# A change to a kernel

A Trainium2 kernel in Tile. Each change is traced through the code before it is run; then its result is given, and at the end why.

## The inputs

From the reference program:

~~~python
D_MODEL = 1024
BATCH = 1
SEQ = 512
DEPTH = 2
GRID_W = 64
CTX_LEN = 256
N_EVEN = (DEPTH + 1) // 2
N_ODD = DEPTH // 2
HEAD_DIM_A = 64
E_A = D_MODEL
HEADS_A = E_A // HEAD_DIM_A
E_B = D_MODEL
LORA_W = 64
LORA_A = 64
SHORT_CONV = 3
E_C = 2 * D_MODEL
CONF_CONV = 31
PROJ_EVEN = 4 * E_A + 4 * E_B
EVEN_SPLITS = [E_A, 2 * E_A, 3 * E_A, 4 * E_A, 4 * E_A + E_B, 4 * E_A + 2 * E_B, 4 * E_A + 3 * E_B]
RMS_EPS = 1e-6
LN_EPS = 1e-5
GN_EPS = 64e-5
kernel_name = "hybrid_rwkv7_shortconv_conformer_dit"
_drawn_inputs = setup_inputs
def setup_inputs(seed: int = 0) -> dict:
    key = jax.random.key(seed)
    ks = iter(jax.random.split(key, 40))
    nrm = lambda shape, s: jax.random.normal(next(ks), shape, jnp.float32) * s
    uni = lambda shape, lo, hi: jax.random.uniform(next(ks), shape, jnp.float32, lo, hi)
    D = D_MODEL
    return {
        "x": nrm((BATCH, SEQ, D), 1.0),
        "c": nrm((BATCH, D), 1.0),
        "ctx": nrm((BATCH, CTX_LEN, D), 1.0),
        "c_ctx": nrm((D,), 1.0),
        "mod_w": nrm((DEPTH, D, 3 * D), 0.5 * D ** -0.5),
        "mod_b": nrm((DEPTH, 3 * D), 0.01),
        "g_pre": 1.0 + nrm((DEPTH, D), 0.02),
        "g_post": 1.0 + nrm((DEPTH, D), 0.02),
        "ev_w_in": nrm((N_EVEN, D, PROJ_EVEN), D ** -0.5),
        "ev_w_out": nrm((N_EVEN, E_A + E_B, D), (E_A + E_B) ** -0.5),
        "ev_mu_rkv": uni((N_EVEN, 3, E_A), 0.0, 1.0),
        "ev_mu_wa": uni((N_EVEN, 2, D), 0.0, 1.0),
        "ev_w0": uni((N_EVEN, 2, E_A), -6.0, -0.5),
        "ev_w1": nrm((N_EVEN, 2, D, LORA_W), D ** -0.5),
        "ev_w2": nrm((N_EVEN, 2, LORA_W, E_A), 0.5 * LORA_W ** -0.5),
        "ev_a0": nrm((N_EVEN, 2, E_A), 0.1),
        "ev_a1": nrm((N_EVEN, 2, D, LORA_A), D ** -0.5),
        "ev_a2": nrm((N_EVEN, 2, LORA_A, E_A), 0.5 * LORA_A ** -0.5),
        "ev_k_k": 0.85 + nrm((N_EVEN, E_A), 0.05),
        "ev_k_a": 1.0 + nrm((N_EVEN, E_A), 0.05),
        "ev_r_k": nrm((N_EVEN, 2, HEADS_A, HEAD_DIM_A), 0.1),
        "ev_lnx_w": 1.0 + nrm((N_EVEN, E_A), 0.02),
        "ev_lnx_b": nrm((N_EVEN, E_A), 0.01),
        "ev_sc_w": nrm((N_EVEN, SHORT_CONV, E_B), SHORT_CONV ** -0.5),
        "od_w_in": nrm((N_ODD, D, 3 * E_C), D ** -0.5),
        "od_dw_w": nrm((N_ODD, CONF_CONV, E_C), CONF_CONV ** -0.5),
        "od_dw_b": nrm((N_ODD, E_C), 0.01),
        "od_ln_w": 1.0 + nrm((N_ODD, E_C), 0.02),
        "od_ln_b": nrm((N_ODD, E_C), 0.01),
        "od_w_out": nrm((N_ODD, E_C, D), E_C ** -0.5),
    }
def setup_inputs(seed=0):
    import zlib
    import numpy as np
    out = dict(_drawn_inputs(seed))
    spreads = {}
    factors = {'mod_b': 3.266,
     'g_pre': 3.867,
     'g_post': 6.965,
     'ev_mu_wa': 3.896,
     'ev_w1': 6.425,
     'ev_w2': 6.448,
     'ev_a0': 7.632,
     'ev_k_k': 22.088,
     'ev_k_a': 2.817,
     'ev_lnx_w': 200.0,
     'ev_lnx_b': 200.0,
     'od_dw_b': 8.0,
     'od_ln_w': 133.541,
     'od_ln_b': 200.0,
     'ctx': 3.237,
     'c_ctx': 7.036}
    for name, (base, spread) in spreads.items():
        noise = np.random.default_rng([zlib.crc32(name.encode()), seed]).standard_normal(out[name].shape)
        drawn = base * np.exp(spread * noise) if base else spread * noise
        out[name] = __import__('jax').numpy.asarray(drawn.astype(out[name].dtype))
    for name, factor in factors.items():
        out[name] = (out[name] * factor).astype(out[name].dtype)
    return out
~~~

## The kernel

This version passes the check below. Parts that the changes do not touch are left out, as marked.

~~~python
import math
from contextlib import ExitStack
import concourse.bass as bass
import concourse.tile as tile
from concourse import mybir
from concourse._compat import with_exitstack
F32 = mybir.dt.float32
F32R = mybir.dt.float32r
AF = mybir.ActivationFunctionType
ALU = mybir.AluOpType
PSUM = bass.MemoryType.PSUM
DRAM = bass.MemoryType.DRAM
P = 128
D = 1024
KT = 8
SEQ = 512
CTX = 256
TOK = CTX + SEQ
NPAIR = 8
CH = 64
NCTX = CTX // CH
NLAT = SEQ // CH
# ... lines 23 to 26 left out
KAPPA = math.exp(-0.5)
# ... lines 28 to 36 left out
def kernel_body(ctx: ExitStack, tc: tile.TileContext, I: dict, out: bass.AP):
    nc = tc.nc
    V, S, G, T = nc.vector, nc.scalar, nc.gpsimd, nc.tensor
    def mm(o, lhsT, rhs, start, stop):
        T.matmul(o, lhsT, rhs, start=start, stop=stop)
    def mm3(o, ah, al, bh, bl, start, stop):
        T.matmul(o, ah, bh, start=start, stop=False)
        T.matmul(o, ah, bl, start=False, stop=False)
        T.matmul(o, al, bh, start=False, stop=stop)
    cp = ctx.enter_context(tc.tile_pool(name="cp", bufs=1))
    dp = ctx.enter_context(tc.tile_pool(name="dp", bufs=1, space=DRAM))
    def const(name, shape, dt=F32):
# ... lines 49 to 55 stand in the diff
    epsr = const("epsr", [P, 3])
    G.memset(ones, 1.0)
    G.memset(epsr[:, 0:1], RMS_EPS)
    G.memset(epsr[:, 1:2], LN_EPS)
# ... lines 60 to 66 stand in the diff
        "g_pre0": I["g_pre"][0], "mod_b0": I["mod_b"][0], "c": I["c"][0], "c_ctx": I["c_ctx"],
        "mu_wa": I["ev_mu_wa"][0], "mu_rkv": I["ev_mu_rkv"][0], "w0": I["ev_w0"][0],
        "a0": I["ev_a0"][0], "k_k": I["ev_k_k"][0], "k_a": I["ev_k_a"][0], "r_k": I["ev_r_k"][0],
        "lnx_w": I["ev_lnx_w"][0], "lnx_b": I["ev_lnx_b"][0], "sc_w": I["ev_sc_w"][0],
        "mod_b1": I["mod_b"][1], "g_pre1": I["g_pre"][1], "g_post": I["g_post"],
        "ln_w": I["od_ln_w"][0], "ln_b": I["od_ln_b"][0],
# ... lines 73 to 78 left out
        for nm, n in grp:
            colpos[nm] = (gi, off, n)
            off += n
    def col(nm, j, n=1):
        gi, off, _ = colpos[nm]
        return colt[gi][:, off + j : off + j + n]
    s2 = const("s2", [P, KT, 2])
# ... lines 86 to 88 left out
    modc1 = const("modc1", [P, 24])
    gsc1 = const("gsc1", [P, 8])
    tanhT = const("tanhT", [P, TOK])
    xaT = const("xaT", [P, TOK])
    ysp = dp.tile([16, P, SEQ], F32, tag="ysp", name="ysp")
    w_in = I["ev_w_in"][0]
    with ExitStack() as l0:
        hpool = l0.enter_context(tc.tile_pool(name="hpool", bufs=1))
# ... lines 97 to 108 stand in the diff
            for j in range(2):
                nc.sync.dma_start(tokt[:, j, :], I["ctx"][0, j * P : (j + 1) * P, :])
            for j in range(4):
                nc.sync.dma_start(tokt[:, 2 + j, :], I["x"][0, j * P : (j + 1) * P, :])
            for gi, grp in enumerate((COLS_A, COLS_B, COLS_C)):
                rows = sp.tile([P, P], F32, tag=f"rows{gi}", name=f"rows{gi}")
                n_all = 0
                for nm, n in grp:
                    src = colsrc[nm]
                    while len(src.shape) > 1:
                        src = src.flatten() if False else src.rearrange(
                            "a b -> (a b)" if len(src.shape) == 2 else "a b c -> (a b c)")
                    nc.scalar.dma_start(rows[n_all : n_all + n, :], src.rearrange("(a b) -> a b", b=P))
                    n_all += n
                pt = ps_at(f"rowsT{gi}")
                T.transpose(pt[:, :n_all], rows[:n_all, :], ident[:n_all, :n_all])
# ... lines 125 to 136 stand in the diff
                                   in1=col("g_pre0", 0, 8).unsqueeze(2).to_broadcast([P, 8, 2]),
                                   op0=ALU.add, op1=ALU.mult)
            ss = sp.tile([P, 6], F32, tag="ss", name="ss")
            junk = sp.tile([P, D], F32, tag="junk", name="junk")
            for j in range(6):
                S.activation(junk, tokt[:, j, :], AF.Square, accum_out=ss[:, j : j + 1])
            rs = sp.tile([P, 6], F32, tag="rs", name="rs")
            S.activation(rs, ss, AF.Sqrt, bias=epsr[:, 0:1], scale=1.0 / D)
# ... lines 145 to 157 left out
            for z in range(2):
                nc.scalar.dma_start(w1c[:, :, z, :], I["ev_w1"][0, z].rearrange("(k p) r -> p k r", p=P))
                nc.scalar.dma_start(a1c[:, :, z, :], I["ev_a1"][0, z].rearrange("(k p) r -> p k r", p=P))
            pwl, pal = ps_mm("pwl"), ps_mm("pal")
            pwc = ps_at("pwc")
            for kt in range(KT):
                hp = sp2.tile([P, 772], F32, tag="hp", name=f"hp{kt}")
                for c0 in (0, 257, 771):
                    G.memset(hp[:, c0 : c0 + (2 if c0 == 257 else 1)], 0.0)
                for (z, o0, n, d0) in ((1, 0, CTX, 1), (0, CTX, SEQ, 259)):
# ... lines 168 to 176 stand in the diff
                for (zi, nm, w, pl) in ((0, "w", w1c, pwl), (1, "a", a1c, pal)):
                    xw = sp2.tile([P, 770], F32, tag="xw" + nm, name=f"xw{nm}{kt}")
                    V.scalar_tensor_tensor(out=xw, in0=dh, scalar=col("mu_wa", zi * 8 + kt), in1=hp[:, 1:771],
                                           op0=ALU.mult, op1=ALU.add)
                    lhs = w[:, kt].rearrange("p a b -> p (a b)")
                    mm(pl, lhs, xw[:, 258:770], kt == 0, kt == KT - 1)
                    mm(pwc[:, zi * CTX : (zi + 1) * CTX], lhs, xw[:, 0:CTX], kt == 0 and zi == 0, kt == KT - 1 and zi == 1)
            S.activation(tanhT[:, 0:CTX], pwc[:, 0:CTX], AF.Tanh)
# ... lines 185 to 308 stand in the diff
                    V.tensor_scalar(out=bon, in0=kd, scalar1=col("r_k", p), scalar2=None, op0=ALU.mult)
                elif lat:
# ... lines 311 to 338 stand in the diff
                        pav = pa[:, : 4 * wdt].rearrange("p (c x) -> p c x", x=wdt)
# ... lines 340 to 365 stand in the diff
            G.memset(X.rearrange("p s t -> p (s t)")[:, 0:1024:33], 1.0)
            for i in range(30, 0, -1):
                m = 31 - i
                tv = tmp[:, : i * m].rearrange("p (a b) -> p a b", b=m)
# ... lines 370 to 530 stand in the diff
            return lp.tile(shape, dt, tag=name, name=name)
        gg = big("gg", [P, 2, D])
        h1h = big("h1h", [P, KT, SEQ], F32R)
        h1l = big("h1l", [P, KT, SEQ], F32R)
        x1d = dp.tile([4, P, D], F32, tag="x1d", name="x1d")
        def w2k(name, dt=F32R):
            return lp.tile([P, 512], dt, tag="w2k", name=name, bufs=40)
        def split(src, name):
            raw = lp.tile([P, 512], F32, tag="raw", name=name + "r", bufs=6)
            dst = raw if len(src.shape) == 2 else raw.rearrange("p (k c) -> p k c", c=src.shape[2])
# ... lines 541 to 545 left out
        with ExitStack() as mo:
            mps = mo.enter_context(tc.tile_pool(name="mps", bufs=1, space=PSUM))
            mp1 = mps.tile([P, 32], F32, tag="mp1", name="mp1")
            for kt in range(KT):
                for q in range(4):
                    mw = lp.tile([P, D], F32, tag="xr", name=f"mw1_{kt}{q}", bufs=8)
                    src = I["mod_w"][0, :, 2048:3072] if q == 0 else I["mod_w"][1, :, (q - 1) * D : q * D]
# ... lines 553 to 563 left out
            for j in range(4):
                pg = mps.tile([P, 512], F32, tag="pg", name=f"pgb{j}", bufs=2)
# ... lines 566 to 606 left out
        cps = l1.enter_context(tc.tile_pool(name="cps", bufs=1, space=PSUM))
# ... lines 608 to 697 left out
        for j in range(16):
# ... lines 699 to 701 left out
            for half in range(2):
                wh, wl = split(src[:, 4 * half : 4 * half + 4, :], f"wz{j}{half}")
                for k in range(4):
                    kt = 4 * half + k
# ... lines 706 to 715 left out
        for mp_ in range(2):
            acc = [[pm_(f"f{mp_}{i}{n}") for n in range(2)] for i in range(2)]
            for j in range(16):
                yh, yl = ys[j]
                for n in range(2):
                    wh, wl = split(w2[j * P : (j + 1) * P, n * 512 : n * 512 + 512], f"wf{mp_}{j}{n}")
# ... lines 722 to 730 left out
def _consts():
    import numpy as np
    f = np.float32
    ident = np.eye(P, dtype=f)
    blk = np.zeros((P, P), f)
# ... lines 736 to 740 left out
    for half in range(2):
# ... lines 742 to 748 left out
    scm = np.ones((P, NLAT * 66), f)
# ... lines 750 to 764 left out
        fwd[r + 1], ker[r + 1] = xr, gi - gr
        fwd[r + 2], ker[r + 2] = xi, gr + gi
        inv[:, r] = yr + yi
        inv[:, r + 1] = yi
        inv[:, r + 2] = -yr
# ... lines 770 to 776 stand in the diff
        "ev_mu_wa", "ev_w0", "ev_w1", "ev_w2", "ev_a0", "ev_a1", "ev_a2", "ev_k_k", "ev_k_a", "ev_r_k",
        "ev_lnx_w", "ev_lnx_b", "ev_sc_w", "od_w_in", "od_dw_w", "od_dw_b", "od_ln_w", "od_ln_b", "od_w_out"]
def kernel(**inputs):
    import numpy as _np
    import concourse.bacc as _bacc
# ... lines 782 to 797 left out
~~~

## The check

Each version is built for the chip and then run in the instruction-level simulator with its race detector on. The run must end, and the outputs must be finite and agree with the reference within bounds. A version can fail by a data race, a semaphore race, a deadlock, NaN or inf, wrong values, a read of memory that it has not written, or a refusal by the build. The simulator fills memory that was never written with NaN and refuses most reads of bytes that still belong to an earlier tile. Tile gives a tile its slot at its first write; tiles of one tag take their slots in the order in which the code first writes them, while other ready work may be reordered; a deadlock over slots is found when the kernel is built.

## Change 1, to the kernel above

~~~diff
--- before.py
+++ after.py
@@ -49,7 +49,7 @@
         return cp.tile(shape, dt, tag=name, name=name)
     ident = const("ident", [P, P])
     blk = const("blk", [P, P])
-    blkm = const("blkm", [P, P])
+    ctr = const("ctr", [P, P])
     maskE = const("maskE", [P, 2, P])
     scm = const("scm", [P, NLAT * 66])
     ones = const("ones", [P, P])
@@ -60,7 +60,7 @@
     G.memset(epsr[:, 2:3], GN_EPS)
     nc.sync.dma_start(ident, I["ident"])
     nc.scalar.dma_start(blk, I["blk"])
-    nc.scalar.dma_start(blkm, I["blkm"])
+    nc.scalar.dma_start(ctr, I["ctr"])
     nc.scalar.dma_start(maskE, I["maskE"])
     nc.scalar.dma_start(scm, I["scm"])
     colsrc = {
@@ -97,12 +97,12 @@
         wp = l0.enter_context(tc.tile_pool(name="wp", bufs=2))
         ps = l0.enter_context(tc.tile_pool(name="ps", bufs=1, space=PSUM))
         def ps_mm(name):
-            return ps.tile([P, 512], F32, tag="mm", name=name, bufs=3)
+            return ps.tile([P, 512], F32, tag="mm", name=name, bufs=2)
         def ps_at(name):
             return ps.tile([P, 512], F32, tag="at", name=name, bufs=2)
-        hh = hpool.tile([P, KT, TOK], F32R, tag="hh", name="hh")
-        hl = hpool.tile([P, KT, TOK], F32R, tag="hl", name="hl")
-        with ExitStack() as st:
+        hlat = tuple(hpool.tile([P, KT, SEQ], F32R, tag=t, name=t) for t in ("hlh", "hll"))
+        def start(hch, hcl):
+            st = ExitStack()
             sp = st.enter_context(tc.tile_pool(name="sp", bufs=1))
             sp2 = st.enter_context(tc.tile_pool(name="sp2", bufs=2))
             tokt = sp.tile([P, 6, D], F32, tag="tokt", name="tokt")
@@ -125,12 +125,14 @@
                 V.tensor_copy(colt[gi], pt[:, :n_all])
             S.activation(s2[:, :, 0], col("c", 0, 8), AF.Silu)
             S.activation(s2[:, :, 1], col("c_ctx", 0, 8), AF.Silu)
-            mp = ps.tile([P, 16, 2], F32, tag="uh", name="mp")
+            mp = ps.tile([P, 16, 2], F32, tag="zo", name="mp", bufs=2)
             for kt in range(KT):
-                mw = sp2.tile([P, 2048], F32, tag="mw", name=f"mw{kt}", bufs=3)
-                nc.gpsimd.dma_start(mw, I["mod_w"][0, kt * P : (kt + 1) * P, 0:2048])
-                for j in range(16):
-                    mm(mp[:, j, :], mw[:, j * P : (j + 1) * P], s2[:, kt, :], kt == 0 and j == 0, kt == KT - 1 and j == 15)
+                for q in range(2):
+                    mw = sp2.tile([P, D], F32, tag="mw", name=f"mw{kt}{q}", bufs=5)
+                    nc.gpsimd.dma_start(mw, I["mod_w"][0, kt * P : (kt + 1) * P, q * D : (q + 1) * D])
+                    for j in range(8):
+                        mm(mp[:, 8 * q + j, :], mw[:, j * P : (j + 1) * P], s2[:, kt, :],
+                           kt == 0 and q == 0 and j == 0, kt == KT - 1 and q == 1 and j == 7)
             V.tensor_tensor(out=modc0, in0=mp, in1=col("mod_b0", 0, 16).unsqueeze(2).to_broadcast([P, 16, 2]),
                             op=ALU.add)
             V.scalar_tensor_tensor(out=gsc0, in0=modc0[:, 8:16, :], scalar=1.0,
@@ -168,9 +170,9 @@
                     V.tensor_scalar(out=hp[:, d0 : d0 + n], in0=xT[:, kt, o0 : o0 + n],
                                     scalar1=gsc0[:, kt, z : z + 1], scalar2=modc0[:, kt, z : z + 1],
                                     op0=ALU.mult, op1=ALU.add)
-                    S.copy(hh[:, kt, o0 : o0 + n], hp[:, d0 : d0 + n])
-                    V.tensor_tensor(out=hl[:, kt, o0 : o0 + n], in0=hp[:, d0 : d0 + n], in1=hh[:, kt, o0 : o0 + n],
-                                    op=ALU.subtract)
+                    dh_, dl_ = (hch, hcl) if z else hlat
+                    S.copy(dh_[:, kt, :], hp[:, d0 : d0 + n])
+                    V.tensor_tensor(out=dl_[:, kt, :], in0=hp[:, d0 : d0 + n], in1=dh_[:, kt, :], op=ALU.subtract)
                 dh = sp2.tile([P, 770], F32, tag="dh", name=f"dh{kt}")
                 G.tensor_tensor(out=dh, in0=hp[:, 0:770], in1=hp[:, 2:772], op=ALU.add)
                 V.scalar_tensor_tensor(out=dh, in0=dh, scalar=0.5, in1=hp[:, 1:771], op0=ALU.mult, op1=ALU.subtract)
@@ -185,124 +187,129 @@
             S.activation(tanhT[:, CTX:], pwl, AF.Tanh)
             S.copy(xaT[:, 0:CTX], pwc[:, CTX : 2 * CTX])
             S.copy(xaT[:, CTX:], pal)
-        wk = l0.enter_context(tc.tile_pool(name="wk", bufs=1))
-        def persist(name, shape):
-            return wk.tile(shape, F32, tag=name, name=name)
-        raw = persist("raw", [P, SEQ + 2])
-        cx = persist("cx", [P, NLAT, 66])
-        sg = persist("sg", [P, NLAT, 66])
-        Nt = persist("Nt", [P, 32, 32])
-        TT = persist("TT", [P, 32, 64])
-        H0 = persist("H0", [P, NPAIR, 2, P])
-        omu = persist("omu", [P, 24])
-        hmu = persist("hmu", [P, 24])
-        oka = persist("oka", [P, 8])
-        G.memset(raw[:, 0:1], 0.0)
+            st.close()
+        cvp = l0.enter_context(tc.tile_pool(name="cvp", bufs=1))
+        cx = cvp.tile([P, NLAT, 66], F32, tag="cx", name="cx")
+        H0 = cvp.tile([P, NPAIR, 2, P], F32, tag="H0", name="H0")
+        omu = cvp.tile([P, 24], F32, tag="omu", name="omu")
+        hmu = cvp.tile([P, 24], F32, tag="hmu", name="hmu")
+        hka = cvp.tile([P, 8], F32, tag="hka", name="hka")
+        oka = cvp.tile([P, 8], F32, tag="oka", name="oka")
+        hcol = cvp.tile([P, 80], F32, tag="hcol", name="hcol")
         G.memset(cx[:, :, 0:66:65], 0.0)
-        G.memset(sg[:, :, 0:66:65], 0.0)
-        G.memset(Nt, 0.0)
-        G.memset(TT, 0.0)
-        uh = ps.tile([P, 512], F32, tag="uh", name="uh", bufs=1)
-        V.memset(uh, 0.0)
+        uhs = [ps.tile([P, 512], F32, tag=f"uh{i}", name=f"uh{i}") for i in range(2)]
+        for u in uhs:
+            V.memset(u, 0.0)
         V.tensor_scalar(out=omu, in0=col("mu_rkv", 0, 24), scalar1=-1.0, scalar2=1.0, op0=ALU.mult, op1=ALU.add)
         V.tensor_scalar(out=hmu, in0=col("mu_rkv", 0, 24), scalar1=0.5, scalar2=None, op0=ALU.mult)
-        V.tensor_scalar(out=oka, in0=col("k_a", 0, 8), scalar1=-1.0, scalar2=1.0, op0=ALU.mult, op1=ALU.add)
+        V.tensor_scalar(out=hka, in0=col("k_a", 0, 8), scalar1=0.5, scalar2=None, op0=ALU.mult)
+        V.tensor_scalar(out=oka, in0=hka, scalar1=-1.0, scalar2=1.0, op0=ALU.mult, op1=ALU.add)
+        half = {}
+        ho = 0
+        for nmh, nh in (("w0", 16), ("a0", 16), ("lnx_w", 8), ("lnx_b", 8), ("sc_w", 24)):
+            V.tensor_scalar(out=hcol[:, ho : ho + nh], in0=col(nmh, 0, nh), scalar1=0.5, scalar2=None, op0=ALU.mult)
+            half[nmh] = ho
+            ho += nh
+        def hc(nmh, j):
+            return hcol[:, half[nmh] + j : half[nmh] + j + 1]
+        env = {}
         def load_w(cb, name):
-            wr = wp.tile([P, KT, P], F32, tag="wr", name="wr" + name, bufs=2)
-            nc.sync.dma_start(wr, w_in[:, cb * P : (cb + 1) * P].rearrange("(k p) c -> p k c", p=P))
-            wh = wp.tile([P, KT, P], F32R, tag="wh", name="wh" + name)
-            wl = wp.tile([P, KT, P], F32R, tag="wl", name="wl" + name)
-            S.copy(wh, wr)
-            V.tensor_tensor(out=wl, in0=wr, in1=wh, op=ALU.subtract)
-            return wh, wl
-        def proj(w, o, t0, n):
+            hv = []
+            for b in range(2):
+                wr = wp.tile([P, 4, P], F32, tag="wr", name=f"wr{name}{b}", bufs=4)
+                nc.sync.dma_start(wr, w_in[b * 512 : b * 512 + 512, cb * P : (cb + 1) * P].rearrange(
+                    "(k p) c -> p k c", p=P))
+                wh = wp.tile([P, 4, P], F32R, tag="wh", name=f"wh{name}{b}", bufs=3)
+                wl = wp.tile([P, 4, P], F32R, tag="wl", name=f"wl{name}{b}", bufs=3)
+                S.copy(wh, wr)
+                V.tensor_tensor(out=wl, in0=wr, in1=wh, op=ALU.subtract)
+                hv.append((wh, wl))
+            return hv
+        def proj(w, o, h, n):
             for kt in range(KT):
-                mm3(o, w[0][:, kt, :], w[1][:, kt, :], hh[:, kt, t0 : t0 + n], hl[:, kt, t0 : t0 + n],
-                    kt == 0, kt == KT - 1)
-        def tl(tag, name, n=SEQ, bufs=1):
-            return wk.tile([P, SEQ], F32, tag=tag, name=name, bufs=bufs)[:, :n]
+                wh, wl = w[kt // 4]
+                mm3(o, wh[:, kt % 4, :], wl[:, kt % 4, :], h[0][:, kt, :], h[1][:, kt, :], kt == 0, kt == KT - 1)
         def ch3(t):
             return t.rearrange("p (c x) -> p c x", x=CH)
-        def shifted(p, which, nm, t0, n):
+        def tl(tag, name, n, bufs=1):
+            return env["wk"].tile([P, env["n"]], F32, tag=tag, name=name, bufs=bufs)[:, :n]
+        def shifted(p, which, nm, n):
             w = load_w(which * 8 + p, nm)
             pl = ps_mm("p" + nm)[:, :n]
-            proj(w, pl, t0, n)
+            proj(w, pl, env["h"], n)
             j = which * 8 + p
             res = tl("rkv"[which] + "_", nm, n)
-            sh = tl("tmp", "sh" + nm, n, 4)
+            sh = tl("tmp", "sh" + nm, n, 3)
+            raw = env["raw"]
             S.copy(raw[:, 1 : n + 1], pl)
-            G.memset(raw[:, n + 1 : n + 2], 0.0)
             S.activation(res, pl, AF.Copy, scale=omu[:, j : j + 1])
             G.tensor_tensor(out=sh, in0=raw[:, 0:n], in1=raw[:, 2 : n + 2], op=ALU.add)
             V.scalar_tensor_tensor(out=res, in0=sh, scalar=hmu[:, j : j + 1], in1=res, op0=ALU.mult, op1=ALU.add)
             return res
-        def rnorm(src, n, floor, bias, name):
-            c = tl("tmp", "rnc" + name, n, 4)
-            V.transpose(c, src)
-            nb = n // 32
-            q = wk.tile([P, SEQ // 32], F32, tag="rnq", name="rnq" + name, bufs=2)
-            cv = c.rearrange("p (a b) -> p a b", b=32)[:, :, 0]
-            if bias is None:
-                S.activation(q[:, :nb], cv, AF.Sqrt)
-                V.tensor_scalar(out=q[:, :nb], in0=q[:, :nb], scalar1=floor, scalar2=None, op0=ALU.max)
-            else:
-                S.activation(q[:, :nb], cv, AF.Sqrt, bias=bias)
-            V.reciprocal(q[:, :nb], q[:, :nb])
-            r = tl("tmp", "rr" + name, n, 4)
-            V.transpose(r.rearrange("p (a b) -> p a b", b=32), q[:, :nb].unsqueeze(2).to_broadcast([P, nb, 32]))
-            return r
-        def prep(p, lat):
-            st = {"lat": lat}
+        def prep(p, lat, q0):
+            wk = env["wk"]
             t0, n, nch = (CTX, SEQ, NLAT) if lat else (0, CTX, NCTX)
             nm = ("l" if lat else "c") + str(p)
             wdt = P if lat else CH
+            nq = 2 * nch
+            st = {"lat": lat, "nm": nm, "p": p, "nch": nch, "q0": q0}
             lw = wk.tile([P, 2, P], F32, tag="lw", name="lw" + nm, bufs=2)
             for z in range(2):
                 nc.scalar.dma_start(lw[64 * z : 64 * z + 64, 0, :], I["ev_w2"][0, z, :, p * P : (p + 1) * P])
                 nc.scalar.dma_start(lw[64 * z : 64 * z + 64, 1, :], I["ev_a2"][0, z, :, p * P : (p + 1) * P])
-            k_ = shifted(p, 1, "k" + nm, t0, n)
-            v_ = shifted(p, 2, "v" + nm, t0, n)
-            r_ = shifted(p, 0, "r" + nm, t0, n) if lat else None
-            sq = tl("tmp", "sq" + nm, n, 4)
+            k_ = shifted(p, 1, "k" + nm, n)
+            v_ = shifted(p, 2, "v" + nm, n)
+            r_ = shifted(p, 0, "r" + nm, n) if lat else None
+            sq = tl("tmp", "sq" + nm, n, 3)
             S.activation(sq, k_, AF.Square, scale=col("k_k", p))
             pl = ps_at("ss" + nm)[:, :n]
             mm(pl, blk, sq, True, True)
-            rk = rnorm(pl, n, 1e-12, None, "k" + nm)
+            ct = tl("tmp", "rnc" + nm, n, 3)
+            V.transpose(ct, pl)
+            nb = n // 32
+            rq = wk.tile([P, nb], F32, tag="rnq", name="rnq" + nm, bufs=2)
+            S.activation(rq, ct.rearrange("p (a b) -> p a b", b=32)[:, :, 0], AF.Sqrt)
+            V.tensor_scalar(out=rq, in0=rq, scalar1=1e-12, scalar2=None, op0=ALU.max)
+            V.reciprocal(rq, rq)
+            rk = tl("tmp", "rr" + nm, n, 3)
+            V.transpose(rk.rearrange("p (a b) -> p a b", b=32), rq.unsqueeze(2).to_broadcast([P, nb, 32]))
             kk = tl("kk", "kk" + nm, n)
             V.scalar_tensor_tensor(out=kk, in0=k_, scalar=col("k_k", p), in1=rk, op0=ALU.mult, op1=ALU.mult)
-            UV = wk.tile([P, NLAT, P], F32, tag="UV", name="UV" + nm)
+            UV = wk.tile([P, nch, P], F32, tag="UV", name="UV" + nm, bufs=env["nb"])
             for g in range(nch // 4):
                 pv = ps_at(f"pv{nm}{g}")
                 for c in range(4):
-                    mm(pv[64:128, c * P : (c + 1) * P], v_[:, (4 * g + c) * CH : (4 * g + c + 1) * CH], ident, True, True)
+                    mm(pv[64:128, c * P : (c + 1) * P], v_[:, (4 * g + c) * CH : (4 * g + c + 1) * CH], ctr, True, True)
                 S.copy(UV[64:128, 4 * g : 4 * g + 4, :], pv[64:128].rearrange("p (c x) -> p c x", x=P))
-            st["UV"] = UV
-            st["PC"], st["AR"], st["BKt"], st["E"] = [], [], [], {}
-            st["N12"] = wk.tile([P, 2 * NLAT, 32], F32, tag="N12", name="N12" + nm)
+            E = wk.tile([P, 2, nq, wdt], F32, tag="E", name="E" + nm, bufs=env["nb"])
+            st["UV"], st["E"] = UV, E
+            st["PC"], st["AR"], st["BKt"] = [], [], []
             if lat:
-                bon = tl("bon", "bon" + nm)
+                bon = tl("bon", "bon" + nm, n, 2)
             for z in range(2):
                 rows = slice(64 * z, 64 * z + 64)
                 ts = slice(t0, t0 + n)
+                sg = env["sg"]
                 pl = ps_at(f"lw{nm}{z}")[:, :n]
                 mm(pl, lw[rows, 0, :], tanhT[rows, ts], True, True)
-                S.activation(sg[:, :nch, 1:65], ch3(pl), AF.Sigmoid, bias=col("w0", z * 8 + p))
+                S.activation(sg[:, :, 1:65], ch3(pl), AF.Tanh, bias=hc("w0", z * 8 + p), scale=0.5)
+                V.tensor_scalar(out=sg[:, :, 1:65], in0=sg[:, :, 1:65], scalar1=1.0, scalar2=None, op0=ALU.add)
                 pl = ps_at(f"la{nm}{z}")[:, :n]
                 mm(pl, lw[rows, 1, :], xaT[rows, ts], True, True)
-                a = tl(f"a{z}", f"a{nm}{z}", n)
-                S.activation(a, pl, AF.Sigmoid, bias=col("a0", z * 8 + p))
-                cum = wk.tile([P, NLAT, 66], F32, tag="P", name=f"P{nm}{z}")[:, :nch, :]
+                a = tl("a", f"a{nm}{z}", n, 1)
+                S.activation(a, pl, AF.Tanh, bias=hc("a0", z * 8 + p), scale=0.5)
+                cum = wk.tile([P, nch, 66], F32, tag="P", name=f"P{nm}{z}")
                 cumf = cum.rearrange("p c x -> p (c x)")
-                sgf = sg[:, :nch, :].rearrange("p c x -> p (c x)")
+                sgf = sg.rearrange("p c x -> p (c x)")
                 V.tensor_tensor_scan(cumf, scm[:, : nch * 66], sgf if z == 0 else sgf[:, ::-1], 0.0, ALU.mult, ALU.add)
-                iP = ch3(tl("tmp", f"iP{nm}{z}", n, 4))
-                S.activation(iP, cum[:, :, 1:65], AF.Exp, scale=KAPPA)
-                S.activation(cum, cum, AF.Exp, scale=-KAPPA)
-                PC = wk.tile([P, NLAT], F32, tag=f"PC{z}", name=f"PC{nm}{z}", bufs=2)
-                G.tensor_copy(PC[:, :nch], cum[:, :, 64])
+                iP = ch3(tl("tmp", f"iP{nm}{z}", n, 3))
+                S.activation(iP, cum[:, :, 1:65], AF.Exp, scale=0.5 * KAPPA)
+                S.activation(cum, cum, AF.Exp, scale=-0.5 * KAPPA)
+                PC = wk.tile([P, nch], F32, tag=f"PC{z}", name=f"PC{nm}{z}", bufs=2 * env["nb"])
+                G.tensor_copy(PC, cum[:, :, 64])
                 st["PC"].append(PC)
                 kd = tl("kd", f"kd{nm}{z}", n)
-                V.tensor_scalar(out=kd, in0=a, scalar1=col("k_a", p), scalar2=oka[:, p : p + 1],
+                V.tensor_scalar(out=kd, in0=a, scalar1=hka[:, p : p + 1], scalar2=oka[:, p : p + 1],
                                 op0=ALU.mult, op1=ALU.add)
                 V.tensor_tensor(out=kd, in0=kd, in1=k_, op=ALU.mult)
                 if lat and z == 0:
@@ -311,28 +318,25 @@
                     V.scalar_tensor_tensor(out=bon, in0=kd, scalar=col("r_k", 8 + p), in1=bon,
                                            op0=ALU.mult, op1=ALU.add)
                     V.tensor_tensor(out=bon, in0=bon, in1=r_, op=ALU.mult)
-                V.tensor_tensor(out=a, in0=a, in1=kk, op=ALU.mult)
-                AR = wk.tile([P, NLAT, P], F32, tag=f"AR{z}", name=f"AR{nm}{z}")
-                BK = wk.tile([P, NLAT, P], F32, tag="BK", name=f"BK{nm}{z}")
-                kka, ba, kdc = ch3(kk), ch3(a), ch3(kd)
-                Pr = cum
-                iPr = iP
+                V.scalar_tensor_tensor(out=a, in0=a, scalar=1.0, in1=kk, op0=ALU.add, op1=ALU.mult)
+                AR = wk.tile([P, nch, wdt], F32, tag="AR", name=f"AR{nm}{z}", bufs=3 if lat else 8)
+                BK = wk.tile([P, nch, P], F32, tag="BK", name=f"BK{nm}{z}")
+                kka, ba, kdc, Pr, iPr = ch3(kk), ch3(a), ch3(kd), cum, iP
                 if z:
                     Pr, iPr = Pr[:, ::-1, :], iP[:, ::-1, :]
                     kka, ba = kka[:, :, ::-1], ba[:, :, ::-1]
-                V.scalar_tensor_tensor(out=AR[:, :nch, 0:CH], in0=kka, scalar=-1.0, in1=Pr[:, :, 0:CH],
+                V.scalar_tensor_tensor(out=AR[:, :, 0:CH], in0=kka, scalar=-1.0, in1=Pr[:, :, 0:CH],
                                        op0=ALU.mult, op1=ALU.mult)
                 if lat:
                     Pi = Pr[:, :, 1:65]
                     V.tensor_tensor(out=AR[:, :, CH:], in0=ch3(r_), in1=Pi[:, :, ::-1] if z else Pi, op=ALU.mult)
-                V.tensor_tensor(out=BK[:, :nch, 0:CH], in0=ba, in1=iPr, op=ALU.mult)
-                V.tensor_tensor(out=BK[:, :nch, CH:], in0=kdc, in1=iPr[:, :, ::-1] if z else iPr, op=ALU.mult)
+                V.scalar_tensor_tensor(out=BK[:, :, 0:CH], in0=ba, scalar=0.5, in1=iPr, op0=ALU.mult, op1=ALU.mult)
+                V.tensor_tensor(out=BK[:, :, CH:], in0=kdc, in1=iPr[:, :, ::-1] if z else iPr, op=ALU.mult)
                 st["AR"].append(AR)
-                BKt = wk.tile([P, NLAT, P], F32, tag=f"BKt{z}", name=f"BKt{nm}{z}")
+                BKt = wk.tile([P, nch, P], F32, tag="BKt", name=f"BKt{nm}{z}", bufs=3 if lat else 8)
                 st["BKt"].append(BKt)
                 for g in range(nch // 4):
-                    E = wk.tile([P, 2, 4, P], F32, tag=f"E{z}{g}", name=f"E{nm}{z}{g}")
-                    st["E"][z, g] = E
+                    u0 = z * nch + 4 * g
                     for h in range(2):
                         hs = slice(64 * h, 64 * h + 64)
                         pa = ps_at(f"pa{nm}{z}{g}{h}")
@@ -340,26 +344,27 @@
                         for c in range(4):
                             cc = 4 * g + c
                             mm(pav[:, c, :], BK[hs, cc, :], AR[hs, cc, 0:wdt], True, True)
-                        V.tensor_tensor(out=E[:, h, :, 0:wdt], in0=pav,
+                        V.tensor_tensor(out=E[:, h, u0 : u0 + 4, :], in0=pav,
                                         in1=maskE[:, z : z + 1, 0:wdt].to_broadcast([P, 4, wdt]), op=ALU.mult)
-                        q0 = z * nch + 4 * g
-                        for b in range(2):
-                            S.copy(Nt[64 * h + 32 * b : 64 * h + 32 * b + 32, q0 : q0 + 4, :],
-                                   E[32 * b : 32 * b + 32, h, :, 32 * b : 32 * b + 32])
-                        G.tensor_copy(st["N12"][64 * h : 64 * h + 32, q0 : q0 + 4, :], E[0:32, h, :, 32:64])
                 for g in range(nch // 4):
                     pb = ps_at(f"pb{nm}{z}{g}")
                     for c in range(4):
                         T.transpose(pb[:, c * P : (c + 1) * P], BK[:, 4 * g + c, :], ident)
                     S.copy(BKt[:, 4 * g : 4 * g + 4, :], pb.rearrange("p (c x) -> p c x", x=P))
+            Nt = env["Nt"]
+            for h in range(2):
+                for b in range(2):
+                    bs = slice(32 * b, 32 * b + 32)
+                    S.copy(Nt[64 * h + 32 * b : 64 * h + 32 * b + 32, q0 : q0 + nq, :], E[bs, h, :, bs])
             if lat:
                 pb = ps_at("pbon" + nm)
                 mm(pb, blk, bon, True, True)
-                V.tensor_tensor(out=bon, in0=pb, in1=v_, op=ALU.mult)
+                V.scalar_tensor_tensor(out=bon, in0=pb, scalar=0.5, in1=v_, op0=ALU.mult, op1=ALU.mult)
                 st["bv"] = bon
-            solve(nm, nch, st)
             return st
-        def solve(nm, nch, st):
+        def solve(sts):
+            wk, Nt = env["wk"], env["Nt"]
+            nm = sts[0]["nm"]
             X = wk.tile([P, 32, 32], F32, tag="X", name="X" + nm)
             V.transpose(X.rearrange("p s t -> p t s"), Nt.rearrange("p q t -> p t q"))
             tmp = wk.tile([P, 256], F32, tag="xtmp", name="xtmp" + nm)
@@ -370,161 +375,195 @@
                 G.tensor_tensor(out=tv, in0=X[:, :i, i : i + 1].to_broadcast([P, i, m]),
                                 in1=X[:, i : i + 1, i + 1 :].to_broadcast([P, i, m]), op=ALU.mult)
                 G.tensor_tensor(out=X[:, :i, i + 1 :], in0=X[:, :i, i + 1 :], in1=tv, op=ALU.add)
-            V.transpose(TT[:, :, 32:64].rearrange("p q t -> p t q"), X.rearrange("p s t -> p t s"))
-            V.transpose(Nt.rearrange("p q s -> p s q"), X)
-            N12 = st["N12"]
-            nq = 2 * nch
-            for h in range(2):
-                r1 = slice(64 * h, 64 * h + 32)
-                V.tensor_copy(TT[r1, 0:nq, 0:32], TT[r1, 0:nq, 32:64])
-            pg = ps_at("pg" + nm)
-            for h in range(2):
-                r1, r2 = slice(64 * h, 64 * h + 32), slice(64 * h + 32, 64 * h + 64)
-                for q in range(nq):
-                    mm(pg[r2, q * 32 : q * 32 + 32], N12[r1, q, :], Nt[r1, q, :], True, True)
-                S.copy(N12[r2, 0:nq, :], pg[r2, : nq * 32].rearrange("p (c x) -> p c x", x=32))
-            px = ps_at("px" + nm)
-            for h in range(2):
-                r1, r2 = slice(64 * h, 64 * h + 32), slice(64 * h + 32, 64 * h + 64)
-                for q in range(nq):
-                    mm(px[r1, q * 32 : q * 32 + 32], N12[r2, q, :], TT[r2, q, 32:64], True, True)
-                S.copy(TT[r1, 0:nq, 32:64], px[r1, : nq * 32].rearrange("p (c x) -> p c x", x=32))
-            V.tensor_copy(TT[0:64, 16 : 16 + nq, :], TT[64:128, 0:nq, :])
+            R1 = Nt
+            R2 = wk.tile([P, 32, 32], F32, tag="R2", name="R2" + nm)
+            V.transpose(R1.rearrange("p q t -> p t q"), X.rearrange("p s t -> p t s"))
+            V.transpose(R2.rearrange("p q s -> p s q"), X)
+            for st in sts:
+                E, nch, q0, nmp = st["E"], st["nch"], st["q0"], st["nm"]
+                nq = 2 * nch
+                N12 = wk.tile([P, nq, 32], F32, tag="N12", name="N12" + nmp)
+                Gs = N12
+                G.tensor_copy(N12[64:96], E[0:32, 1, :, 32:64])
+                for h in range(2):
+                    for b in range(2):
+                        src = R1[64 * h + 32 * b : 64 * h + 32 * b + 32, q0 : q0 + nq, :]
+                        bs = slice(32 * b, 32 * b + 32)
+                        V.tensor_copy(E[bs, h, :, bs], src)
+                pg = ps_at("pg" + nmp)
+                px = ps_at("px" + nmp)
+                for h in range(2):
+                    r1, r2 = slice(64 * h, 64 * h + 32), slice(64 * h + 32, 64 * h + 64)
+                    for q in range(nq):
+                        lh = N12[64:96, q, :] if h else E[0:32, 0, q, 32:64]
+                        mm(pg[r2, q * 32 : q * 32 + 32], lh, R2[r1, q0 + q, :], True, True)
+                    S.copy(Gs[r2], pg[r2, : nq * 32].rearrange("p (c x) -> p c x", x=32))
+                for h in range(2):
+                    r1, r2 = slice(64 * h, 64 * h + 32), slice(64 * h + 32, 64 * h + 64)
+                    for q in range(nq):
+                        mm(px[r1, q * 32 : q * 32 + 32], Gs[r2, q, :], R1[r2, q0 + q, :], True, True)
+                    S.copy(E[0:32, h, :, 32:64], px[r1, : nq * 32].rearrange("p (c x) -> p c x", x=32))
         def two(t, ca, cb):
             lo, hi = min(ca, cb), max(ca, cb)
             return t[:, lo : hi + 1 : hi - lo, :]
-        def chain(p, st):
-            lat = st["lat"]
-            nch = NLAT if lat else NCTX
-            nm = ("l" if lat else "c") + str(p)
+        def scale_H(st, H, i):
+            t = env["wk"].tile([P, 2, P], F32, tag="HP", name=f"HP{st['nm']}_{i}", bufs=env["nh"])
+            for z in range(2):
+                V.tensor_scalar(out=t[:, z, :], in0=H[:, z, :], scalar1=st["PC"][z][:, i : i + 1], scalar2=None,
+                                op0=ALU.mult)
+            return t
+        def chain_step(st, i):
+            wk = env["wk"]
+            lat, nch, nm, p = st["lat"], st["nch"], st["nm"], st["p"]
             UV, E, BKt, AR, PC = st["UV"], st["E"], st["BKt"], st["AR"], st["PC"]
             W = P if lat else CH
-            if lat:
-                Osb = wk.tile([P, NLAT, P], F32, tag="Osb", name=f"Osb{p}")
-            def scale_H(H, i):
-                t = wk.tile([P, 2, P], F32, tag="HP", name=f"HP{nm}_{i}", bufs=2)
-                for z in range(2):
-                    G.tensor_scalar(out=t[:, z, :], in0=H[:, z, :], scalar1=PC[z][:, i : i + 1], scalar2=None,
-                                    op0=ALU.mult)
-                return t
-            H = H0[:, p] if lat else None
-            HP = scale_H(H, 0) if lat else None
-            for i in range(nch):
-                cs = (i, nch - 1 - i)
-                zo = ps.tile([P, 2, P], F32, tag="zo", name=f"zo{nm}_{i}", bufs=2)
+            uh = uhs[p % 2]
+            if i == 0:
+                st["H"] = H0[:, p] if lat else None
+                st["HP"] = scale_H(st, st["H"], 0) if lat else None
+                if lat:
+                    st["O"] = wk.tile([P, NLAT, P], F32, tag="Osb", name=f"Osb{p}")
+            H, HP = st["H"], st["HP"]
+            cs = (i, nch - 1 - i)
+            zo = ps.tile([P, 2, P], F32, tag="zo", name=f"zo{nm}_{i}", bufs=2)
+            for z in range(2):
+                c = cs[z]
+                if H is not None:
+                    mm(zo[0:W, z, :], AR[z][:, c, 0:W], H[:, z, :], z == 0, False)
+                for h in range(2):
+                    mm(zo[0:64, z, 64 * h : 64 * h + 64], E[64:128, h, z * nch + c, 0:CH],
+                       UV[64:128, c, 64 * h : 64 * h + 64], H is None and z == 0 and h == 0, z == 1 and h == 1)
+            Zs = wk.tile([64, 2, P], F32, tag="Zs", name=f"Zs{nm}_{i}", bufs=2)
+            V.tensor_copy(Zs, zo[0:64])
+            for z in range(2):
+                for h in range(2):
+                    mm(uh[0:64, z * P + 64 * h : z * P + 64 * h + 64], E[0:64, h, z * nch + cs[z], 0:CH],
+                       Zs[:, z, 64 * h : 64 * h + 64], True, True)
+            uv = uh[0:64, 0:256].rearrange("p (z x) -> p z x", x=P)
+            if cs[1] < cs[0]:
+                uv = uv[:, ::-1, :]
+            S.copy(two(UV[0:64], *cs), uv)
+            if not lat or i < nch - 1:
                 for z in range(2):
                     c = cs[z]
-                    if H is not None:
-                        mm(zo[0:W, z, :], AR[z][:, c, 0:W], H[:, z, :], z == 0, False)
                     for h in range(2):
-                        mm(zo[0:64, z, 64 * h : 64 * h + 64], E[z, c // 4][64:128, h, c % 4, 0:CH],
-                           UV[64:128, c, 64 * h : 64 * h + 64], H is None and z == 0 and h == 0, z == 1 and h == 1)
-                Zs = wk.tile([64, 2, P], F32, tag="Zs", name=f"Zs{nm}_{i}", bufs=2)
-                V.tensor_copy(Zs, zo[0:64])
+                        hs = slice(64 * h, 64 * h + 64)
+                        o = 256 + z * P + 64 * h
+                        mm(uh[hs, o : o + 64], BKt[z][:, c, hs], UV[:, c, hs], True, True)
+                if not lat and i == nch - 1:
+                    Hn = H0[:, p]
+                else:
+                    Hn = wk.tile([P, 2, P], F32, tag="H", name=f"H{nm}_{i}", bufs=env["nh"])
                 for z in range(2):
-                    q = z * nch + cs[z]
+                    pc = PC[z][:, i : i + 1]
+                    src = uh[:, 256 + z * P : 256 + (z + 1) * P]
+                    if H is None:
+                        V.tensor_scalar(out=Hn[:, z, :], in0=src, scalar1=pc, scalar2=None, op0=ALU.mult)
+                    else:
+                        V.scalar_tensor_tensor(out=Hn[:, z, :], in0=src, scalar=pc, in1=HP[:, z, :],
+                                               op0=ALU.mult, op1=ALU.add)
+                st["H"] = Hn
+                if i < nch - (2 if lat else 1):
+                    st["HP"] = scale_H(st, Hn, i + 1)
+            if lat:
+                for z in range(2):
+                    c = cs[z]
                     for h in range(2):
-                        mm(uh[0:64, z * P + 64 * h : z * P + 64 * h + 64], TT[0:64, 16 * h + q, :],
-                           Zs[:, z, 64 * h : 64 * h + 64], True, True)
-                uv = uh[0:64, 0:256].rearrange("p (z x) -> p z x", x=P)
+                        hs = slice(64 * h, 64 * h + 64)
+                        mm(zo[64:128, z, hs], E[:, h, z * nch + c, CH:], UV[:, c, hs], False, z == 1 and h == 1)
+                src = zo[64:128]
                 if cs[1] < cs[0]:
-                    uv = uv[:, ::-1, :]
-                S.copy(two(UV[0:64], *cs), uv)
-                if not lat or i < nch - 1:
-                    for z in range(2):
-                        c = cs[z]
-                        for h in range(2):
-                            hs = slice(64 * h, 64 * h + 64)
-                            o = 256 + z * P + 64 * h
-                            mm(uh[hs, o : o + 64], BKt[z][:, c, hs], UV[:, c, hs], True, True)
-                    if not lat and i == nch - 1:
-                        Hn = H0[:, p]
-                    else:
-                        Hn = wk.tile([P, 2, P], F32, tag="H", name=f"H{nm}_{i}", bufs=2)
-                    for z in range(2):
-                        pc = PC[z][:, i : i + 1]
-                        src = uh[:, 256 + z * P : 256 + (z + 1) * P]
-                        if H is None:
-                            V.tensor_scalar(out=Hn[:, z, :], in0=src, scalar1=pc, scalar2=None, op0=ALU.mult)
-                        else:
-                            V.scalar_tensor_tensor(out=Hn[:, z, :], in0=src, scalar=pc, in1=HP[:, z, :],
-                                                   op0=ALU.mult, op1=ALU.add)
-                    H = Hn
-                    if i < nch - (2 if lat else 1):
-                        HP = scale_H(H, i + 1)
-                if lat:
-                    for z in range(2):
-                        c = cs[z]
-                        for h in range(2):
-                            hs = slice(64 * h, 64 * h + 64)
-                            mm(zo[64:128, z, hs], E[z, c // 4][:, h, c % 4, CH:], UV[:, c, hs], False, z == 1 and h == 1)
-                    src = zo[64:128]
-                    if cs[1] < cs[0]:
-                        src = src[:, ::-1, :]
-                    dst = two(Osb[64:128], *cs)
-                    if i < nch // 2:
-                        V.tensor_copy(dst, src)
-                    else:
-                        V.tensor_tensor(out=dst, in0=src, in1=dst, op=ALU.add)
-            if lat:
-                finish(p, st, Osb)
+                    src = src[:, ::-1, :]
+                dst = two(st["O"][64:128], *cs)
+                if i < nch // 2:
+                    S.copy(dst, src)
+                else:
+                    V.tensor_tensor(out=dst, in0=src, in1=dst, op=ALU.add)
         def gate(p, cb, nm):
             w = load_w(cb + p, f"{nm}{p}")
             pz = ps_mm(f"p{nm}{p}")
-            proj(w, pz, CTX, SEQ)
-            g = tl("gz" + nm, f"g{nm}{p}")
-            S.activation(g, pz, AF.Sigmoid)
-            V.tensor_tensor(out=g, in0=pz, in1=g, op=ALU.mult)
+            proj(w, pz, hlat, SEQ)
+            g = cvp.tile([P, SEQ], F32, tag="gz", name=f"g{nm}{p}", bufs=2)
+            S.activation(g, pz, AF.Tanh, scale=0.5)
+            V.scalar_tensor_tensor(out=g, in0=g, scalar=1.0, in1=pz, op0=ALU.add, op1=ALU.mult)
             return g
-        def finish(p, st, Osb):
-            gz = gate(p, 24, "za")
+        def finish(st):
+            wk, p, Osb = env["wk"], st["p"], st["O"]
+            O3 = Osb[64:128].rearrange("p c (h x) -> p (c h) x", x=CH)
+            sq = wk.tile([P, NLAT * 2, CH], F32, tag="X", name=f"osq{p}")
+            S.activation(sq[64:128], O3, AF.Square)
+            rq = wk.tile([P, 16], F32, tag="orq", name=f"orq{p}")
+            V.tensor_reduce(rq[64:128], sq[64:128], mybir.AxisListType.X, ALU.add)
+            S.activation(rq[64:128], rq[64:128], AF.Sqrt, bias=epsr[64:128, 2:3], scale=1.0 / CH)
+            V.reciprocal(rq[64:128], rq[64:128])
+            V.tensor_tensor(out=O3, in0=O3, in1=rq[64:128].unsqueeze(2).to_broadcast([64, 16, CH]), op=ALU.mult)
             po = ps_at(f"po{p}")
             for c in range(NLAT):
                 T.transpose(po[:, c * CH : (c + 1) * CH], Osb[64:128, c, :], ident[64:128, 64:128])
-            oT = tl("oT", f"oT{p}")
-            S.copy(oT, po)
-            pm = ps_at(f"pm{p}")
-            mm(pm, blkm, oT, True, True)
-            V.tensor_tensor(out=oT, in0=oT, in1=pm, op=ALU.subtract)
-            sq = tl("tmp", f"osq{p}", SEQ, 4)
-            S.activation(sq, oT, AF.Square)
-            pv = ps_at(f"pvar{p}")
-            mm(pv, blkm, sq, True, True)
-            rs = rnorm(pv, SEQ, None, epsr[:, 2:3], f"o{p}")
-            V.tensor_tensor(out=oT, in0=oT, in1=rs, op=ALU.mult)
-            V.scalar_tensor_tensor(out=oT, in0=oT, scalar=col("lnx_w", p), in1=st["bv"], op0=ALU.mult, op1=ALU.add)
-            V.scalar_tensor_tensor(out=oT, in0=oT, scalar=col("lnx_b", p), in1=gz, op0=ALU.add, op1=ALU.mult)
+            gz = gate(p, 24, "za")
+            oT = tl("tmp", f"oT{p}", SEQ, 3)
+            V.scalar_tensor_tensor(out=oT, in0=po, scalar=hc("lnx_w", p), in1=st["bv"], op0=ALU.mult, op1=ALU.add)
+            V.scalar_tensor_tensor(out=oT, in0=oT, scalar=hc("lnx_b", p), in1=gz, op0=ALU.add, op1=ALU.mult)
             nc.sync.dma_start(ysp[p], oT)
         def conv_branch(p):
             w = load_w(40 + p, f"cg{p}")
             pcg = ps_mm(f"pcg{p}")
-            proj(w, pcg, CTX, SEQ)
-            cg = tl("cg", f"cg{p}")
+            proj(w, pcg, hlat, SEQ)
+            cg = cvp.tile([P, SEQ], F32, tag="cg", name=f"cg{p}")
             S.copy(cg, pcg)
             w = load_w(48 + p, f"xb{p}")
             pxb = ps_mm(f"pxb{p}")
-            proj(w, pxb, CTX, SEQ)
+            proj(w, pxb, hlat, SEQ)
             V.tensor_tensor(out=cx[:, :, 1:65], in0=ch3(pxb), in1=ch3(cg), op=ALU.mult)
-            yb = tl("yb", f"yb{p}")
-            V.tensor_scalar(out=ch3(yb), in0=cx[:, :, 0:64], scalar1=col("sc_w", p), scalar2=None, op0=ALU.mult)
+            yb = cvp.tile([P, SEQ], F32, tag="yb", name=f"yb{p}")
+            V.tensor_scalar(out=ch3(yb), in0=cx[:, :, 0:64], scalar1=hc("sc_w", p), scalar2=None, op0=ALU.mult)
             for j in (1, 2):
-                V.scalar_tensor_tensor(out=ch3(yb), in0=cx[:, :, j : j + 64], scalar=col("sc_w", 8 * j + p),
+                V.scalar_tensor_tensor(out=ch3(yb), in0=cx[:, :, j : j + 64], scalar=hc("sc_w", 8 * j + p),
                                        in1=ch3(yb), op0=ALU.mult, op1=ALU.add)
             w = load_w(32 + p, f"bg{p}")
             pbg = ps_mm(f"pbg{p}")
-            proj(w, pbg, CTX, SEQ)
+            proj(w, pbg, hlat, SEQ)
             V.tensor_tensor(out=yb, in0=pbg, in1=yb, op=ALU.mult)
             gz = gate(p, 56, "zb")
             G.tensor_tensor(out=yb, in0=yb, in1=gz, op=ALU.mult)
             nc.sync.dma_start(ysp[8 + p], yb)
-        work = [(p, False) for p in range(NPAIR)] + [(p, True) for p in range(NPAIR)]
-        st = prep(*work[0])
-        for i, (p, lat) in enumerate(work):
-            chain(p, st)
-            if i + 1 < len(work):
-                st = prep(*work[i + 1])
-            if i >= NPAIR:
-                conv_branch(p)
+        def phase(pool, lat):
+            n, nch = (SEQ, NLAT) if lat else (CTX, NCTX)
+            env.update(wk=pool, n=n, h=hlat if lat else (hch, hcl), nb=2 if lat else 4, nh=2 if lat else 8)
+            for nm, shape in (("raw", [P, n + 2]), ("sg", [P, nch, 66]), ("Nt", [P, 32, 32])):
+                env[nm] = pool.tile(shape, F32, tag=nm, name=nm + str(lat))
+            G.memset(env["raw"][:, 0 : n + 2 : n + 1], 0.0)
+            G.memset(env["sg"][:, :, 0:66:65], 0.0)
+            if lat:
+                G.memset(env["Nt"], 0.0)
+        with ExitStack() as pc_:
+            pch = pc_.enter_context(tc.tile_pool(name="pch", bufs=1))
+            hch = pch.tile([P, KT, CTX], F32R, tag="hch", name="hch")
+            hcl = pch.tile([P, KT, CTX], F32R, tag="hcl", name="hcl")
+            start(hch, hcl)
+            pcx = pc_.enter_context(tc.tile_pool(name="pcx", bufs=1))
+            phase(pcx, False)
+            for b in range(2):
+                sts = [prep(4 * b + j, False, 8 * j) for j in range(4)]
+                solve(sts)
+                for i in range(NCTX):
+                    for st in sts:
+                        chain_step(st, i)
+                for j in range(4):
+                    conv_branch(4 * b + j)
+        with ExitStack() as pl_:
+            plt = pl_.enter_context(tc.tile_pool(name="plt", bufs=1))
+            phase(plt, True)
+            sts = [prep(0, True, 0)]
+            solve(sts[0:1])
+            for p in range(NPAIR):
+                if p + 1 < NPAIR:
+                    sts.append(prep(p + 1, True, 0))
+                for i in range(NLAT):
+                    chain_step(sts[p], i)
+                if p + 1 < NPAIR:
+                    solve(sts[p + 1 : p + 2])
+                finish(sts[p])
     with ExitStack() as l1:
         lp = l1.enter_context(tc.tile_pool(name="lp", bufs=1))
         def big(name, shape, dt=F32):
@@ -770,7 +809,7 @@
     inv[:, NPROD - 1] = 1
     dbe = np.zeros((NPROD, 1))
     dbe[NPROD - 1] = 1
-    return {"ident": ident, "blk": blk, "blkm": blk / f(64), "maskE": m, "scm": scm,
+    return {"ident": ident, "blk": blk, "ctr": ident - blk / f(64), "maskE": m, "scm": scm,
             "dfw": np.concatenate([fwd.T, fwd.T], 0).astype(f), "dft": ker.T.astype(f).copy(),
             "dbe": dbe.astype(f), "dinv": inv.T.astype(f).copy()}
 _INS = ["x", "c", "ctx", "c_ctx", "mod_w", "mod_b", "g_pre", "g_post", "ev_w_in", "ev_w_out", "ev_mu_rkv",
~~~

### Trace

1. The diff in order.
 - Const `blkm` becomes `ctr`, in `cp`, the DMA and `_consts`.
 - PSUM tag `mm` goes from 3 to 2 buffers. `mp` moves to tag `zo`. `uh` becomes `uh0` and `uh1`.
 - `hh`/`hl` become `hlat` (in `hpool`) and `hch`/`hcl` (in `pch`).
 - The `with ExitStack() as st:` block becomes `def start(hch, hcl):`. `mw` is halved in width with 5 buffers.
 - Pool `cvp` holds `cx`, `H0`, `omu`, `hmu`, `hka`, `oka`, `hcol`.
 - `load_w`, `proj`, `shifted` and `prep` are rewritten. Sigmoids become tanh with halved constants.
 - E is one tile per pair. `TT` is gone, and the solved triangle is written back into E.
 - `chain` becomes `chain_step`. `finish` loses the mean step.
 - The driver becomes `start`, then `phase`, context batches of four pairs, and the latent loop.

2. PSUM banks. Each tile of 512 fp32 is one 2 KiB bank: `mm` 2 + `at` 2 + `zo` 2 + `uh0` 1 + `uh1` 1 = 8, and the Trainium skill's page "PSUM — Partial Sum Buffer" gives 8 per partition. `mp` is 32 fp32 per partition and sits in one `zo` slot. The sum closes.

3. `mp` accumulation. `kt == 0 and q == 0 and j == 0` starts once; kt=0, q=1, j=0 has start False on column 8, whose bit the first start cleared, so it overwrites. At kt=7 it adds. Correct.

4. Halved constants. With t = tanh(x/2), `sg` holds t+1 = 2·sigmoid, and both exponentials use `0.5 * KAPPA`. Columns 0 and 65 stay 0, since the +1 touches 1:65 only. `kd` = t·hka + (1 − hka) equals 1 − k_a + k_a·sigmoid. `a` = (t+1)·kk is twice the old product, and `BK` takes 0.5. `g` is twice silu, and `lnx_w`, `lnx_b`, `sc_w` and `bon` are halved. `ctr` = I − blk/64 removes the mean over each head's value columns; the recurrence is linear in those columns, so O has zero mean. The algebra closes.

5. The solve. Does E[0:64, h, q, 0:64] equal the old `TT`? The old one held R1 on both diagonal blocks, `px` in the upper right and zero in the lower left. Now `V.tensor_copy(E[bs, h, :, bs], src)` fills the diagonals and `S.copy(E[0:32, h, :, 32:64], px...)` the upper right. Rows 32:64, columns 0:32 come from the mask product. The mask-building lines are left out; the old `TT` zeros there and the use of only `E[0:32, h, :, 32:64]` as the coupling block point to a triangular mask. For h=1 the coupling is saved by `G.tensor_copy(N12[64:96], ...)` before it is overwritten. Operands pair on partitions 0:32 or 64:96 for `pg`, and 32:64 or 96:128 for `px`. Context q0 = 0, 8, 16, 24 with nq = 8 fills all 32 `Nt` slots, so no memset is needed there. In the latent phase slots 16..31 become the identity after one solve; their diagonal is overwritten with 1.0 again, so they remain harmless.

6. Slots over the latent loop. `AR` has 3: pair 0 takes 0 and 1, pair 1 z=0 takes 2, and pair 1 z=1 waits for slot 0. Can chain 0 finish meanwhile? It first-writes only `zo`, `Zs`, `H`, `HP` and `Osb`, none of which `prep(1)` writes. So the chain drains and slot 0 frees. `BKt` behaves alike. `bon` has 2; `prep(2)` follows `finish(0)` in the code. `H` in context has 8: steps 0 and 1 take four each, and step 2 reuses step 0's. No cycle appears.

7. `uhs`. The off-diagonal zeros of each H block come from the memsets. Each is 512 columns wide, and the later starts clear bits only, not data. Both banks are memset, so pairs with p%2 = 0 or 1 both read zeros there.

8. The moved start block: who writes the column table, and when? `col` returns `colt[gi][:, off + j : off + j + n]`. The printed writer is `V.tensor_copy(colt[gi], pt[:, :n_all])`, fed by the transposes of `rows`. That line is now inside `def start(hch, hcl):`, whose body ends with `st.close()`. A definition emits no instruction.

9. After the definition, at the indentation of the `l0` block, the tracer runs `cvp = l0.enter_context(...)`, the memsets, then `V.tensor_scalar(out=omu, in0=col("mu_rkv", 0, 24), ...)`. The same holds for `hmu`, for `hka` from `col("k_a", 0, 8)`, and for `hcol` from `w0`, `a0`, `lnx_w`, `lnx_b`, `sc_w` (16+16+8+8+24 = 72 of 80 columns). The only call is `start(hch, hcl)`, under `with ExitStack() as pc_:` further down, after the defs and after these reads. In the old order the `with` block ran in place, before `omu`.

10. Could another line fill `colt` sooner? Lines 73 to 78 and 86 to 88 are left out. They stand before the `rows` DMAs, which hold the parameter rows, and the printed `tensor_copy` is what brings those rows into columns. No printed write of `colt` precedes `omu`. Could scheduling save it? Dependencies follow code order: the later write of `colt` is ordered after the earlier read, not before it. The first reader therefore sees a `cp` tile that nothing has written, or a tile with no slot yet. Every schedule has this.

11. The remaining moved reads. `gsc0`, `modc0` and `s2` are read inside `start` after their writes. `hlat` is written in `start` and read in `conv_branch` later. `tanhT` and `xaT` are written before `prep`. `hka` to `oka` is in order, though its source is the unwritten column table. `raw` gets both edges from `raw[:, 0 : n + 2 : n + 1]`, columns 0 and n+1, once per phase, and `S.copy` writes 1..n. These close.

12. Weighing. The PSUM count, the algebra, the solve and the slot order hold on the printed lines. The certain fault is the read of `colt` by `omu` and its neighbours ahead of `start`. It precedes any arithmetic that could show as NaN or wrong values in an output. The forecast is a read of memory never written, first at the `omu` instruction.

Verdict before the run: it reads memory that it has not written, or goes out of bounds (chance of passing: 4 in 100).

### Result

The version read memory that it had not written, or went out of bounds.

~~~text
RuntimeError: Attempt to read data for sbuf tensor cols0_76 (id: 13) accessed memory that's uninitialized
~~~

## Trying a fix

Steps 9 and 10 found this fault: `cols0_76` (id 13) is one of the `colt` tiles, read for `omu`, `hmu` or `hcol` before `start` fills it. The repair must place these derived constants, `oka` included, after `start(hch, hcl)` and before their users in `prep` and `conv_branch`.

~~~diff
--- before.py
+++ after.py
@@ -201,14 +201,5 @@
         for u in uhs:
             V.memset(u, 0.0)
-        V.tensor_scalar(out=omu, in0=col("mu_rkv", 0, 24), scalar1=-1.0, scalar2=1.0, op0=ALU.mult, op1=ALU.add)
-        V.tensor_scalar(out=hmu, in0=col("mu_rkv", 0, 24), scalar1=0.5, scalar2=None, op0=ALU.mult)
-        V.tensor_scalar(out=hka, in0=col("k_a", 0, 8), scalar1=0.5, scalar2=None, op0=ALU.mult)
-        V.tensor_scalar(out=oka, in0=hka, scalar1=-1.0, scalar2=1.0, op0=ALU.mult, op1=ALU.add)
         half = {}
-        ho = 0
-        for nmh, nh in (("w0", 16), ("a0", 16), ("lnx_w", 8), ("lnx_b", 8), ("sc_w", 24)):
-            V.tensor_scalar(out=hcol[:, ho : ho + nh], in0=col(nmh, 0, nh), scalar1=0.5, scalar2=None, op0=ALU.mult)
-            half[nmh] = ho
-            ho += nh
         def hc(nmh, j):
             return hcol[:, half[nmh] + j : half[nmh] + j + 1]
@@ -542,4 +533,13 @@
             hcl = pch.tile([P, KT, CTX], F32R, tag="hcl", name="hcl")
             start(hch, hcl)
+            V.tensor_scalar(out=omu, in0=col("mu_rkv", 0, 24), scalar1=-1.0, scalar2=1.0, op0=ALU.mult, op1=ALU.add)
+            V.tensor_scalar(out=hmu, in0=col("mu_rkv", 0, 24), scalar1=0.5, scalar2=None, op0=ALU.mult)
+            V.tensor_scalar(out=hka, in0=col("k_a", 0, 8), scalar1=0.5, scalar2=None, op0=ALU.mult)
+            V.tensor_scalar(out=oka, in0=hka, scalar1=-1.0, scalar2=1.0, op0=ALU.mult, op1=ALU.add)
+            ho = 0
+            for nmh, nh in (("w0", 16), ("a0", 16), ("lnx_w", 8), ("lnx_b", 8), ("sc_w", 24)):
+                V.tensor_scalar(out=hcol[:, ho : ho + nh], in0=col(nmh, 0, nh), scalar1=0.5, scalar2=None, op0=ALU.mult)
+                half[nmh] = ho
+                ho += nh
             pcx = pc_.enter_context(tc.tile_pool(name="pcx", bufs=1))
             phase(pcx, False)
~~~

Every `col` read now follows the write of its `colt` tile in code order, so each read waits for that write. The `half` dictionary is filled before the first call of `hc`. Pools and tile sizes stay as they were, so no space total changes. The run stopped early, so a fault in the rewritten solve, chain or numerics could still be hidden; the printed algebra and slot counts close, which makes a pass likely. Chance of passing: 82 in 100.

The patched version passed the check.

The run confirms that `omu`, `hmu`, `hka`, `oka` and `hcol`, computed after `start(hch, hcl)`, follow the writes they need, and that nothing behind them fails the check; the patched version was not run on a chip. The patch cures the fault and keeps the whole change. It gives up only the early place of these few instructions. That `cols0_76` is a `colt` tile rests on left-out lines. No other printed reader of `colt` needs moving.

## Why change 1 failed

The deciding rule comes from the check and from code order: bytes must be written before they are read, and a later write in the code waits for an earlier read. Before the change the `with ExitStack() as st:` block ran in place, so the write of `colt` came before `omu` and its neighbours.

On a chip (not run) the code settles it: `omu`, `hmu`, `hka`, `oka` and `hcol` would be computed once from stale SBUF and never recomputed. The outputs would be wrong.

The trace in hindsight. Steps 8 to 10 decided it, and they hold. Recounted: 2+2+2+1+1 = 8 PSUM banks, 16+16+8+8+24 = 72 of 80 `hcol` columns, 4 × 8 = 32 `Nt` slots.

Step 5 leaned on left-out mask lines for the zeros in the lower left. Step 10 met left-out lines 73 to 78 and 86 to 88, and the failing run settles that nothing there fills the bytes that were read; it says nothing of the other column tiles. The pass of the patched version supports steps 2 to 7, whose lines it keeps, except that it moves the instructions that compute the halved constants of step 4.

To carry over. When a block that ran in place is turned into a function called later, list every tile it writes and check that each reader left at the old place still comes after the call.
